# A change to a kernel

A Trainium2 kernel in raw Bass. Each change is traced through the code before it is run; then its result is given, and at the end why.

## The inputs

From the reference program:

~~~python
D_MODEL = 1024
BATCH = 1
SEQ = 512
DEPTH = 2
N_MEM = 256
GRID_W = 64
EPS = 1e-6
FOURIER_GROUPS = 4
FOURIER_GROUP_DIM = D_MODEL // 8
FOURIER_WIDTH = FOURIER_GROUPS * FOURIER_GROUP_DIM
NA_HEADS = 4
NA_HEAD_DIM = D_MODEL // 8
NA_WIDTH = NA_HEADS * NA_HEAD_DIM
NA_KH = 8
NA_KW = 16
AB_IN_WIDTH = FOURIER_WIDTH + 3 * NA_WIDTH
AB_OUT_WIDTH = FOURIER_WIDTH + NA_WIDTH
CONV_WIDTH = 3
XA_HEADS = 4
XA_HEAD_DIM = D_MODEL // XA_HEADS
D_FF = 2 * D_MODEL
N_EVEN = (DEPTH + 1) // 2
N_ODD = DEPTH // 2
DEPTH_2 = 1
RET_HEADS = 8
RET_DK = 64
RET_DV = 128
DN_HEADS = 8
DN_DK = 128
DN_DV = 128
CHUNK = 128
SHORT_CONV = 4
FFN_CONV = 3
D_FF_2 = 2816
ROPE_BASE = 10000.0
GN_EPS = 1e-5
RET_QK = RET_HEADS * RET_DK
RET_V = RET_HEADS * RET_DV
DN_QK = DN_HEADS * DN_DK
DN_V = DN_HEADS * DN_DV
SPLITS = (RET_QK, RET_QK, RET_V, RET_V, DN_QK, DN_QK, DN_V, DN_V, DN_HEADS, DN_HEADS, D_MODEL, D_MODEL)
D_IN = sum(SPLITS)
DN_CONV_CH = 2 * DN_QK + DN_V
def setup_inputs(seed=0):
    out = dict(first_inputs(seed))
    for name, value in second_inputs(seed + 1).items():
        if name != "x":
            out[name + "_2"] = value
    return out
def setup_inputs(seed=0):
    import zlib
    import numpy as np
    out = dict(_drawn_inputs(seed))
    spreads = {}
    factors = {'rpb': 8.0,
     'ffn_conv_b': 2.687,
     'ret_norm_g_2': 3.455,
     'dn_norm_g_2': 3.848,
     'ffn_conv_b_2': 8.0}
    for name, (base, spread) in spreads.items():
        noise = np.random.default_rng([zlib.crc32(name.encode()), seed]).standard_normal(out[name].shape)
        drawn = base * np.exp(spread * noise) if base else spread * noise
        out[name] = __import__('jax').numpy.asarray(drawn.astype(out[name].dtype))
    for name, factor in factors.items():
        out[name] = (out[name] * factor).astype(out[name].dtype)
    return out
~~~

## The kernel

This version passes the check below. Parts that the changes do not touch are left out, as marked.

~~~python
from contextlib import ExitStack
import concourse.bass as bass
import numpy as np
from concourse import mybir
F32 = mybir.dt.float32
F32R = mybir.dt.float32r
ACT = mybir.ActivationFunctionType
ALU = mybir.AluOpType
AX = mybir.AxisListType
P = 128
D = 1024
KT = D // P
T = 512
# ... lines 14 to 18 left out
RING = 5
LEAD = RING - 1
KB = 1024
NA_H = 4
# ... lines 23 to 32 left out
DN_H = 8
NCH = T // P
# ... lines 35 to 59 left out
def program(nc, ins, out):
    ctx = ExitStack()
    with ctx:
        def sb(name, shape, dt=F32):
            return ctx.enter_context(nc.sbuf_tensor(name, shape, dt))
        def sem(name):
            return ctx.enter_context(nc.semaphore(name))
# ... lines 67 to 73 left out
        R = sb("R", [P, T])
# ... lines 75 to 85 left out
        ps = ctx.enter_context(nc.psum_tensor("ps", [P, 8, T], F32))
        def at(name, kb, shape, dt=F32):
            return nc.alloc_sbuf_tensor_at(name, shape, dt, offset=a0 + int(kb * KB))
        ident = cst[:, CONSTS["ident"], :]
        ones = cst[:, CONSTS["ones"], :]
        def by_column(ap):
            return bass.AP(ap.tensor, ap.offset + P - 1, [list(ap.ap[0]), [-1, ROWS], [P, NCH], [-ROWS, NA_Q]])
# ... lines 93 to 96 left out
        def in_rows(ap):
            return ap.rearrange("p (i t j) -> p i t j", i=ROWS, t=NCH)
# ... lines 99 to 104 left out
        def by_parity(ap):
            return ap.rearrange("p (u two) -> p two u", two=2)
        def pcol(name, i=0, n=1):
            c = PARAM_COLS[name][0] + i
            return par[:, c:c + n]
        HID = at("HID", 0, [P, BIG_SLOTS, T], F32R)
        Y0, SCR, TL = 0, 32, 88
        YH = HID[:, 0:KT, :]
        YL = HID[:, KT:2 * KT, :]
        XP = at("XP", 0, [P, KT, T])
        Q = at("Q", SCR, [P, NA_H, T])
        K = at("K", SCR + 8, [P, NA_H, T])
        V = at("V", SCR + 16, [P, NCH, NA_H * P])
        ZC = at("ZC", SCR + 24, [P, NA_H, 4 * P])
        FE = at("FE", SCR + 32, [P, NA_H, 5, P])
        FC = at("FC", SCR + 42, [P, 4, T // 2])
        AB = at("AB", SCR + 46, [P, 2, NA_H, T // 2])
        GC = at("GC", TL + 14, [P, 2 * P])
# ... lines 123 to 130 stand in the diff
        VX = at("VX", TL + 8, [P, 2, D])
        M = at("M", TL + 16, [P, KT, NMEM])
        ML = at("ML", TL + 16, [P, KT, NMEM], F32R)
        MH = at("MH", TL + 26, [P, KT, NMEM], F32R)
        QX = at("QX", SCR, [P, KT, T])
        PX = at("PX", SCR + 16, [P, 2, NCH, NMEM])
        PTX = at("PTX", SCR + 24, [P, 2, 2, T])
        MSQ = at("MSQ", SCR, [P, KT, NMEM])
        MACC = at("MACC", SCR + 8, [P, NMEM])
        MLN = at("MLN", SCR + 9, [P, NMEM])
        MR = at("MR", SCR + 10, [P, NMEM])
        F1 = 64
        GP = at("GP", F1, [P, 2, T + 2])
        CV = at("CV", F1 + 4.5, [P, 2, T])
        EG = at("EG", F1 + 8.5, [P, 2, T])
        UU = at("UU", F1 + 12.5, [P, 2, T])
        HF = at("HF", F1 + 16.5, [P, 2, T])
        CS = at("CS", SCR, [P, 4, T])
        VP = at("VP", SCR + 8, [P, 4, T + 2])
        CVC = at("CVC", SCR + 17, [P, 4, T])
        TY = at("TY", SCR + 25, [P, 4, T])
        ACC2, SQ2 = at("ACC2", TL, [P, T]), at("SQ2", TL + 2, [P, T])
        RQ = at("RQ", SCR, [P, 4, T])
        RK = at("RK", SCR + 8, [P, 4, T])
        RV = at("RV", SCR + 16, [P, NCH, RET_H * P])
        RO = at("RO", SCR + 32, [P, RET_H, T])
# ... lines 157 to 167 left out
        TG = at("TG", SCR, [P, KT, T])
# ... lines 169 to 206 left out
        phases = [("in0", W["w_in_ab"][0], KT, cols(*range(0, 2048, UC))),
                  ("out0", W["w_out_ab"][0], KT, cols(0, UC))]
# ... lines 209 to 229 left out
        first, count = {}, {}
# ... lines 231 to 258 left out
        out_stored = sem("out_stored")
        h_upd = sem("h_upd")
        sq_done = sem("sq_done")
        x_hi = sem("x_hi")
        x_lo = sem("x_lo")
        acc_done = sem("acc_done")
        st_done = sem("st_done")
        ln_done = sem("ln_done")
        r_done = sem("r_done")
        lnc_done, rc_done = sem("lnc_done"), sem("rc_done")
        in0_z = sem("in0_z")
        fold_done = sem("fold_done")
        vc_done = sem("vc_done")
        f1_done = sem("f1_done")
        f1_out = sem("f1_out")
# ... lines 274 to 280 stand in the diff
        kv_out = sem("kv_out")
        q_out = sem("q_out")
        xa_s, xa_mx, xa_nm, xa_exp, xa_rr, xa_p, xa_t, xa_pt, xa_pv, xa_hi, xa_lo = [
            sem(f"xa_{x}") for x in ("s", "mx", "nm", "exp", "rr", "p", "t", "pt", "pv", "hi", "lo")]
        ffn_dve = sem("ffn_dve")
        ffn_act = sem("ffn_act")
        cm_dve = sem("cm_dve")
        cm_act = sem("cm_act")
        pad_zero = sem("pad_zero")
        pad_d = sem("pad_d")
        t_loaded = sem("t_loaded")
        l_loaded = sem("l_loaded")
        rqk_out, rv_out, rot_done, rot_out = [sem(x) for x in ("rqk_out", "rv_out", "rot_done", "rot_out")]
        ret_s, ret_sc, ret_dec, ret_o, ret_sq, ret_v, ret_ln, ret_rn, ret_ro = [
            sem(f"ret_{x}") for x in ("s", "sc", "dec", "o", "sq", "v", "ln", "rn", "ro")]
# ... lines 296 to 316 left out
        RPS = ["out0", "wo0", "down0", "out1", "wo1", "down1", "wo2", "down2"]
        rp_index = {n: i for i, n in enumerate(RPS)}
        gain_after = {"out0": "xa0", "wo0": "ffn0", "down0": "mix1", "out1": "xa1", "wo1": "ffn1", "down1": None,
# ... lines 320 to 327 left out
        rows_dram = nc.dram_tensor("rows_dram", (2, DN_H, T), F32, kind="Internal").ap()
# ... lines 329 to 335 left out
        def _(sp):
# ... lines 337 to 350 left out
            for name, mat, nk, groups in phases:
                u0, per = first[name], nk // 2
                if name == "rqk":
                    sp.wait_ge(h_upd, KT * (rp_index["wo1"] + 1))
                    for tab, src in ((COS, "rot_cos"), (SIN, "rot_sin"), (AGE, "age")):
                        sp.dma_start(tab[:, :], ins[src]).then_inc(t_loaded, 16)
# ... lines 357 to 372 left out
                for g in range(len(groups)):
# ... lines 374 to 377 left out
                    for k in range(per):
# ... lines 379 to 382 left out
                        if name == "out0" and (g, k) == (0, per - 1):
                            sp.wait_ge(f1_done, NA_H)
# ... lines 385 to 391 left out
                    if name == "in0" and g == 1:
# ... lines 393 to 395 left out
                        for tab, src in ((BE[:, :, :, :, :, :], "bias_edge"), (BI[:, :, :, :, :], "bias_inner")):
                            sp.dma_start(tab, ins[src]).then_inc(b_loaded, 16)
# ... lines 398 to 403 left out
        def _(pool):
            nc.gpsimd.memset(eps_c[:, 0:1], EPS)
            nc.gpsimd.memset(eps_c[:, 1:2], GN_EPS).then_inc(pad_zero, 1)
            def lo(u):
                s = u % RING
                pool.wait_ge(hi_done, u)
                nc.gpsimd.tensor_tensor(w_lo[:, s, :, :], w_raw[:, s, :, :], w_hi[:, s, :, :].bitcast(F32),
                                        ALU.subtract).then_inc(lo_done, 1)
            for j in range(2):
                pool.wait_ge(w0_hi, j + 1)
                nc.gpsimd.tensor_tensor(w_lo[:, 0, j, :], w_raw[:, 0, j, :], w_hi[:, 0, j, :].bitcast(F32),
                                        ALU.subtract).then_inc(lo_done if j else w0_lo, 1)
            early = first["out0"]
            for u in range(1, early):
                lo(u)
            pool.wait_ge(b_loaded, 32)
            def keep(tab, base, sign):
                nc.gpsimd.affine_select(out=tab, in_=tab, compare_op=ALU.is_ge, fill=-1e30, base=base,
                                        pattern=[[0, NA_H], [0, ROWS], [sign * 8, 8]],
                                        channel_multiplier=sign).then_inc(b2_sel, 1)
            def from_column(tab, x0, low):
                keep(tab, 8 * (x0 - low), 1)
            def to_column(tab, x0, high):
                keep(tab, 8 * (high - x0) + 7, -1)
            from_column(BE[:, :, 0, 0, :, :], 0, 7)
            to_column(BE[:, :, 0, 2, :, :], 16, 22)
            from_column(BE[:, :, 1, 0, :, :], 0, 15)
            to_column(BE[:, :, 1, 2, :, :], 16, 30)
            from_column(BI[:, :, 3, :, :], 0, 15)
# ... lines 433 to 438 stand in the diff
        def _(act):
            state = {"split": 0}
            def split(u):
                s = u % RING
                act.wait_ge(w_loaded[s], load_value[u])
                nc.scalar.activation(w_hi[:, s, :, :], w_raw[:, s, :, :], ACT.Copy).then_inc(hi_done, 1)
            def split_to(end):
                while state["split"] < min(end, n_units):
                    split(state["split"])
                    state["split"] += 1
            def norm_inputs(j, c, gain):
                nc.scalar.activation(ACC[:, :] if c == 0 else SQ[:, :], H[:, c, :], ACT.Square).then_inc(sq_done, 1)
                if gain is None:
                    if c >= 2:
# ... lines 453 to 457 left out
                nc.scalar.activation(XH[:, c, :], H[:, c, :], ACT.Copy, scale=gain_of(gain, c)).then_inc(x_hi, 1)
            def residual(name):
                j = rp_index[name]
                for g in range(2):
                    split_to(first[name] + count[name] // 2 * (g + 1) + LEAD)
                    for c in range(4 * g, 4 * g + 4):
                        act.wait_ge(h_upd, KT * j + c + 1)
                        if c >= 2:
                            act.wait_ge(acc_done, 7 * (j + 1) + c - 1)
                        norm_inputs(j + 1, c, gain_after[name])
            def rms(name, columns=False):
                n = norm_of[name]
                if name in first:
                    split_to(first[name] + (1 if name.startswith("up") else 3) + LEAD)
# ... lines 472 to 489 left out
            for c in range(KT):
# ... lines 491 to 494 left out
                nc.scalar.activation(XH[:, c, :], XP[:, c, :], ACT.Copy, scale=gain_of("mix0", c)).then_inc(x_hi, 1)
                if c == 0:
                    act.wait_ge(w0_loaded, 16)
                    nc.scalar.activation(w_hi[:, 0, 0, :], w_raw[:, 0, 0, :], ACT.Copy).then_inc(w0_hi, 1)
                elif c == 1:
                    act.wait_ge(w_loaded[0], 16)
                    nc.scalar.activation(w_hi[:, 0, 1, :], w_raw[:, 0, 1, :], ACT.Copy).then_inc(w0_hi, 1)
                if c >= 2:
                    act.wait_ge(acc_done, c - 1)
                nc.scalar.activation(ACC[:, :] if c == 0 else SQ[:, :], XP[:, c, :], ACT.Square).then_inc(sq_done, 1)
                if c % 2:
                    split_to(min(c // 2 + 2, RING))
            act.wait_ge(c_loaded, 32)
            rms("in0")
            split_to(first["in0"] + count["in0"] + LEAD)
# ... lines 510 to 522 stand in the diff
                    act.wait_ge(na_t, s - 1)
                w = NA_WIDE[s % 2]
                for k in range(2):
                    i = 2 * s + k
                    nc.scalar.activation(PR[:, s % 2, k * w:(k + 1) * w], S[:, s % 2, k * w:(k + 1) * w], ACT.Exp,
                                         bias=sm[:, i:i + 1], scale=-1.0,
                                         accum_out=sm[:, 16 + i:17 + i]).then_inc(na_exp, 1)
            def na_probs(s):
                act.wait_ge(na_t, s + 1)
                if s >= 2:
                    act.wait_ge(na_pv, s - 1)
                n = 3 + s % 2
                nc.scalar.activation(PT[:, s % 2, 0:n, :], ps[:, 2 + s % 2, 0:n * P].rearrange("p (k q) -> p k q", q=P),
# ... lines 536 to 553 stand in the diff
                    split_to(u0 + 4 * g + 4 + LEAD)
                    act.wait_ge(w_used, u0 + 4 * g + 4)
                    b = 4 * (g % 2)
                    if g < 2:
                        nc.scalar.activation(KX[:, 4 * g:4 * g + 4, :], ps[:, b:b + 4, 0:NMEM], ACT.Copy).then_inc(kv_out, 1)
                    else:
                        nc.scalar.activation(VX[:, :, (g - 2) * T:(g - 1) * T], ps[:, b:b + 2, :], ACT.Copy).then_inc(kv_out, 1)
            def cross(l):
                def xe(h):
                    n = 4 * l + h
                    act.wait_ge(xa_nm, n + 1)
                    if h >= 2:
                        act.wait_ge(xa_t, n - 1)
                    for t in range(NCH):
                        b = 2 * (h % 2) + t // 2
# ... lines 569 to 573 left out
                def out_hi(h):
                    act.wait_ge(xa_pv, 4 * l + h + 1)
                    b = 4 + 2 * (h % 2)
                    nc.scalar.activation(YH[:, 2 * h:2 * h + 2, :], ps[:, b:b + 2, :], ACT.Copy).then_inc(xa_hi, 1)
                def probs_t(h):
# ... lines 579 to 582 left out
                    nc.scalar.activation(PTX[:, h % 2, :, :], ps[:, b:b + 2, :], ACT.Copy).then_inc(xa_pt, 1)
# ... lines 584 to 586 left out
            def ffn(l):
# ... lines 588 to 591 left out
                for g in range(ng):
                    split_to(u0 + 4 * g + 4 + LEAD)
# ... lines 594 to 597 left out
                    split_to(u0 + 4 * g + 5 + LEAD)
                    act.wait_ge(ffn_dve, g * FD + nd + 9)
                    nc.scalar.activation(HID[:, 2 * g:2 * g + 2, :], HF[:, :, :], ACT.Copy).then_inc(ffn_act, 1)
            def conv_mixer():
                u0 = first["in1"]
                for q in range(2):
                    for g in range(3):
                        split_to(u0 + 4 * (3 * q + g + 1) + LEAD)
                    act.wait_ge(cm_dve, 18 * q + 17)
                    nc.scalar.activation(YH[:, 4 * q:4 * q + 4, :], TY[:, :, :], ACT.Copy).then_inc(cm_act, 1)
            split_to(first["out0"] + 3 + LEAD)
# ... lines 609 to 613 left out
            nc.scalar.activation(MH[:, :, :], M[:, :, :], ACT.Copy).then_inc(m_hi, 1)
            residual("out0")
            for l in range(2):
                if l == 1:
                    rms("in1")
                    conv_mixer()
                    residual("out1")
                kv_evac(l)
                rms(f"q{l}")
                split_to(first[f"q{l}"] + count[f"q{l}"] + LEAD)
                cross(l)
                residual(f"wo{l}")
# ... lines 626 to 629 left out
                residual(f"down{l}")
            def retention():
# ... lines 632 to 635 left out
                half = P // 4
                for b, x in enumerate((RQ, RK)):
                    split_to(first["rqk"] + 4 * (b + 1) + LEAD)
# ... lines 639 to 641 left out
                    for i in range(4):
                        o = i ^ 1
                        moved = nc.scalar.activation(RT[o * half:(o + 1) * half, :, :], x[i * half:(i + 1) * half, :, :],
                                                     ACT.Copy, scale=-1.0 if i % 2 else 1.0)
                    moved.then_inc(rot_done, 1)
                split_to(first["rv"] + 4 + LEAD)
# ... lines 648 to 650 left out
                for g in range(2):
                    split_to(first["rgate"] + 4 * (g + 1) + LEAD)
# ... lines 653 to 668 left out
            def decay_rows():
# ... lines 670 to 686 left out
                nc.scalar.activation(TC[:, :, :, :], ps[:, 1, 0:4 * NCH * DN_H].rearrange("p (a n h) -> p a n h", a=4, n=NCH),
                                     ACT.Copy).then_inc(ab_act, 1)
            def spread(i):
                act.wait_ge(rows_saved, 32)
                src = bass.AP(rows_dram.tensor, 2 * i * T, [[0, P], [DN_H * T, 2], [T, 2], [1, T]])
                nc.scalar.dma_start(GB[:, :, :, :], src).then_inc(gb_loaded, 16)
            def delta(q):
# ... lines 694 to 709 left out
                split_to(u0 + 4 + LEAD)
                silu(0, VB)
                split_to(u0 + 8 + LEAD)
                silu(1, QN)
                square(0, QN, SQq)
                split_to(u0 + 12 + LEAD)
# ... lines 716 to 718 left out
                split_to(u0 + 16 + LEAD)
                inverse_norm(1, LNk)
                for pr in range(2):
# ... lines 722 to 733 left out
                    for dst, bank, a in ((KD, 2, 3), (VB, 3, 0)):
                        for p in range(2):
                            h, hh = m + p, 2 * pr + p
                            act.wait_ge(dp_tr, m + p + 1)
                            for c in range(NCH):
                                last = nc.scalar.activation(dst[:, hh, c * P:(c + 1) * P],
                                                            ps[:, pb(p) + bank, c * P:(c + 1) * P], ACT.Copy,
                                                            scale=TC[:, a, c, h:h + 1])
                            last.then_inc(dp_kv, 1)
                for n in range(NCH):
                    for hh in range(4):
                        act.wait_ge(sc_vn, 16 * q + 4 * n + hh + 1)
                        nc.scalar.activation(VS[:, hh, :], ps[:, hh, P:2 * P], ACT.Copy).then_inc(sc_vc, 1)
                act.wait_ge(sc_o, q + 1)
                nc.scalar.activation(SQo[:, :, :], ps[:, 4:8, :], ACT.Square).then_inc(do_sq, 1)
                nc.scalar.activation(DO[:, 4 * q:4 * q + 4, :], ps[:, 4:8, :], ACT.Copy).then_inc(do_sq, 1)
                split_to(first["dvqk1" if q == 0 else "dz"] + 3 + LEAD)
# ... lines 751 to 755 left out
            def ffn2():
                u0, ng = first["up2"], FF2 // 256
                for g in range(ng):
                    split_to(u0 + 4 * g + 5 + LEAD)
# ... lines 760 to 762 left out
                    nc.scalar.activation(HID[:, 2 * g:2 * g + 2, :], HF2[:, :, :], ACT.Copy).then_inc(up2_act, 1)
            def block2():
                rms("rqk")
                for i, (dst, src) in enumerate(((LNT[:, :], SQ[:, :]), (LNC[:, :], sm[:, 108:112]))):
# ... lines 767 to 769 left out
                    nc.scalar.activation(dst, src, ACT.Ln, bias=eps_c[:, 0:1]).then_inc(bn_act, 1)
                for i, (dst, src) in enumerate(((SQ[:, :], LNT[:, :]), (sm[:, 108:112], LNC[:, :]))):
                    act.wait_ge(bn_act, i + 1)
                    nc.scalar.activation(dst, src, ACT.Exp, scale=-0.5).then_inc(bn_act, 1)
                retention()
                for g in range(2):
                    act.wait_ge(rg_dve, 2 * g + 3)
                    nc.scalar.activation(YH[:, 4 * g:4 * g + 4, :], TG[:, 4 * g:4 * g + 4, :], ACT.Copy).then_inc(rg_act, 1)
                for g in range(2):
                    split_to(first["gater"] + 4 * (g + 1) + LEAD)
# ... lines 780 to 782 left out
                split_to(first["dab"] + 1 + LEAD)
# ... lines 784 to 787 left out
                for g in range(2):
                    split_to(first["dz"] + 4 * (g + 1) + LEAD)
# ... lines 790 to 792 left out
                    nc.scalar.activation(YH[:, 4 * g:4 * g + 4, :], DO[:, 4 * g:4 * g + 4, :], ACT.Copy).then_inc(dz_act, 1)
# ... lines 794 to 797 left out
                for g in range(2):
                    split_to(first["dnbr"] + 4 * (g + 1) + LEAD)
                    act.wait_ge(dn_dve, 3 * g + 2)
                    nc.scalar.activation(NH[:, 4 * g:4 * g + 4, :], MG[:, 4 * g:4 * g + 4, :], ACT.Copy).then_inc(dn_act, 1)
                residual("wo2")
                rms("up2")
                ffn2()
                residual("down2")
# ... lines 806 to 808 left out
        def _(pe):
            def products(u, k, bank, x_hi_t, x_lo_t, tokens_out, start, stop):
                slot = u % RING
                pe.wait_ge(lo_done, u + 1)
                for m in range(4):
                    for j in range(2):
                        kt = 2 * k + j
                        for n in range(3):
                            wt = w_lo[:, slot, j, :] if n == 2 else w_hi[:, slot, j, :]
                            xt = x_lo_t[:, kt, :] if n == 1 else x_hi_t[:, kt, :]
# ... lines 819 to 825 left out
            def group(u0, units, bank, xh, xl, ready=None, tokens_out=False, after=None):
                for k in range(units):
                    if ready is not None:
                        for kt in (2 * k, 2 * k + 1):
                            for s, v in ready(kt):
                                pe.wait_ge(s, v)
                    products(u0 + k, k, bank, xh, xl, tokens_out, k == 0, k == units - 1)
                    if after is not None and k == 2:
                        after()
# ... lines 835 to 852 left out
            def x_ready(name):
                before = {"up0": "wo0", "up1": "wo1", "up2": "wo2", "in1": "down0", "rqk": "down1"}.get(name)
                first_half = [(h_upd, KT * rp_index[before] + 4)] if before else []
                return lambda kt: (first_half if kt == 0 else []) + [(x_lo, KT * norm_of[name] + kt + 1)]
# ... lines 857 to 873 left out
            for k in range(1, 4):
                for kt in (2 * k, 2 * k + 1):
                    pe.wait_ge(x_lo, kt + 1)
# ... lines 877 to 881 left out
            stat_read("in0")
            group(u0 + 4, 4, 4, XH, XL)
            pe.wait_ge(in0_z, 1)
            group(u0 + 8, 4, 0, XH, XL)
            pe.wait_ge(in0_z, 2)
            group(u0 + 12, 4, 4, XH, XL, tokens_out=True)
            pe.wait_ge(f_loaded, 32)
            pe.wait_ge(in0_z, 3)
            pe.wait_ge(fold_done, 12)
            for g in range(NA_H):
                for i in range(4):
                    mm = nc.tensor.matmul(ps[:, g, i * P:(i + 1) * P], FE[:, g, i, :], GC[:, (i % 2) * P:(i % 2 + 1) * P],
                                          start=True, stop=i != 1)
                    if i == 1:
# ... lines 896 to 903 stand in the diff
                                          start=i % 2 == 0, stop=i % 2 == 1)
                mm.then_inc(f2_done, 1)
            def scores(s):
# ... lines 907 to 912 stand in the diff
                                              K[:, h, 64 * b0:64 * b0 + 192], start=True, stop=True)
                else:
                    for k, t in enumerate((1, 2)):
                        near = K[:, h, P * t:P * (t + 1)]
                        far = bass.AP(near.tensor, near.offset + P, [list(near.ap[0]), [-192, 2], [1, 64]])
                        for n, keys in enumerate((near, far)):
                            mm = nc.tensor.matmul(ps[:, 1, k * 256 + n * P:k * 256 + (n + 1) * P], Q[:, h, t * P:(t + 1) * P],
                                                  keys, start=True, stop=True)
                mm.then_inc(na_s, 1)
            def transposes(s):
# ... lines 923 to 928 stand in the diff
            def values(s):
                h = s // 2
# ... lines 931 to 937 stand in the diff
                else:
                    parts = ((1, V[:, 1, hc], 0, VC[:, 1, hc], 1), (2, V[:, 2, hc], 2, VC[:, 2, hc], 3))
                for t, v0, c0, v1, c1 in parts:
                    nc.tensor.matmul(ps[:, 4 + h, t * P:(t + 1) * P], v0, PT[:, s % 2, c0, :], start=True, stop=False)
                    mm = nc.tensor.matmul(ps[:, 4 + h, t * P:(t + 1) * P], v1, PT[:, s % 2, c1, :], start=False, stop=True)
# ... lines 943 to 954 stand in the diff
                group(u, units, 0, xh, xl, ready, after=after)
                if after is not None:
                    pe.wait_ge(m_ln, 1)
                group(u + units, units, 4, xh, xl)
            def mem_stat():
                pe.wait_ge(m_acc, 1)
                nc.tensor.matmul(ps[:, MEM_BANK, 0:NMEM], ones, MACC[:, :], start=True, stop=True).then_inc(m_st, 1)
            def kv(l):
                u0 = first[f"kv{l}"]
                rp = KT * (rp_index[f"out{l}"] + 1)
                pe.wait_ge(m_done, 2)
                for g in range(4):
                    if g < 2:
                        pe.wait_ge(h_upd, rp - 4 + 4 * g)
# ... lines 969 to 971 left out
                    for k in range(4):
# ... lines 973 to 975 left out
                        for m in range(4 if g < 2 else 2):
                            for j in range(2):
                                kt = 2 * k + j
                                for n in range(3):
                                    wt = w_lo[:, s, j, :] if n == 2 else w_hi[:, s, j, :]
                                    xt = ML[:, kt, :] if n == 1 else MH[:, kt, :]
                                    begin, end = kt == 0 and n == 0, kt == KT - 1 and n == 2
# ... lines 983 to 1024 left out
            def ffn(l):
                name = f"up{l}"
                u0, ng = first[name], FF1 // 256
                nd = FD * ng * l
                group(u0, 4, 0, XH, XL, x_ready(name), after=stats(name))
                stat_read(name)
                group(u0 + 4, 4, 4, XH, XL)
                for g in range(2, ng):
                    pe.wait_ge(ffn_dve, nd + FD * (g - 2) + 8)
                    group(u0 + 4 * g, 4, 4 * (g % 2), XH, XL)
                u0 = first[f"down{l}"]
                nf = FF1 // P
                pe.wait_ge(ffn_dve, nd + FD * (ng - 2) + 8)
                group(u0, nf // 2, 0, HID[:, 0:nf, :], HID[:, nf:2 * nf, :],
                      lambda kt: [(ffn_dve, nd + FD * (kt // 2 + 1))])
                group(u0 + nf // 2, nf // 2, 4, HID[:, 0:nf, :], HID[:, nf:2 * nf, :])
# ... lines 1041 to 1047 stand in the diff
                        if g == 0:
                            group(u0, 4, 0, XH, XL, x_ready("in1"), after=stats("in1"))
                            stat_read("in1")
                        else:
                            if g >= 2:
                                pe.wait_ge(cm_dve, 18 * ((g - 2) // 3) + (1, 2, 16)[(g - 2) % 3])
                            group(u0 + 4 * g, 4, 4 * (g % 2), XH, XL)
                    pe.wait_ge(cm_dve, 18 + 16)
                    residual("out1", 4, YH, YL, lambda kt: [(cm_dve, 18 * (kt // 4) + 18)])
                kv(l)
                pe.wait_ge(kv_out, 4 * l + 3)
                u0 = first[f"q{l}"]
                group(u0, 4, 0, XH, XL, x_ready(f"q{l}"), after=stats(f"q{l}", [(kv_out, 4 * l + 4)]))
                stat_read(f"q{l}")
                group(u0 + 4, 4, 4, XH, XL)
                cross(l)
                residual(f"wo{l}", 4, YH, YL, lambda kt: [(xa_lo, 4 * l + kt // 2 + 1)])
# ... lines 1065 to 1107 left out
            def delta(q):
# ... lines 1109 to 1113 left out
                group(u0, 4, bv, XH, XL, after=decay_columns if q == 0 else out_stats(0))
# ... lines 1115 to 1223 left out
            def ffn2():
                u0, ng = first["up2"], FF2 // 256
                group(u0, 4, 0, XH, XL, x_ready("up2"), after=stats("up2"))
# ... lines 1227 to 1234 left out
                ready = lambda kt: [(up2_dve, FD2 * (kt // 2 + 1))]
# ... lines 1236 to 1240 left out
                for m in range(4):
                    for k in (nk - 2, nk - 1):
                        s = (u1 + k) % RING
                        pe.wait_ge(lo_done, u1 + k + 1)
                        for j in range(2):
                            kt = 2 * k + j
                            for n in range(3):
                                wt = (w_lo if n == 2 else w_hi)[:, s, j, m * P:(m + 1) * P]
                                mm = nc.tensor.matmul(ps[:, m, :], wt, (hl if n == 1 else hh)[:, kt, :],
# ... lines 1250 to 1257 left out
            def pair(name, freed, xh=XH, xl=XL, ready=None, after=None):
                for g in range(2):
                    for s, v in freed[g]:
                        pe.wait_ge(s, v)
                    group(first[name] + 4 * g, 4, 4 * g, xh, xl, ready, after=after if g == 0 else None)
            def block2():
                u0 = first["rqk"]
                group(u0, 4, 0, XH, XL, x_ready("rqk"), after=stats("rqk"))
# ... lines 1266 to 1273 left out
                pair("retbr", [[(gr_dve, 1)], [(gr_dve, 2)]], YH, YL, lambda kt: [(rg_dve, 2 * (kt // 4) + 4)])
# ... lines 1275 to 1279 left out
                for kt in range(KT):
                    for n, (a, b) in enumerate(((hi, XH), (hi, XL), (lo, XH))):
                        mm = nc.tensor.matmul(ps[:, 0, :], a[:, kt, :], b[:, kt, :], start=kt == 0 and n == 0,
                                              stop=kt == KT - 1 and n == 2)
# ... lines 1284 to 1286 left out
                pair("dz", [[], [(do_ln, 2)]], after=out_stats(1))
                pair("dnbr", [[(dz_dve, 1)], [(dz_dve, 4)]], YH, YL, lambda kt: [(dz_dve, 3 * (kt // 4) + 3)])
                pair("wo2", [[(dn_dve, 1)], [(dn_dve, 4)]], NH, NL, lambda kt: [(dn_dve, 3 * (kt // 4) + 3)])
# ... lines 1290 to 1293 left out
        def _(dve):
# ... lines 1295 to 1301 left out
            def norm_inputs(j, c, gain):
# ... lines 1303 to 1312 left out
                nc.vector.scalar_tensor_tensor(out=XL[:, c, :], in0=H[:, c, :], scalar=gain_of(gain, c),
                                               in1=XH[:, c, :].bitcast(F32), op0=ALU.mult,
                                               op1=ALU.subtract).then_inc(x_lo, 1)
            def residual(name, flip=0):
                j = rp_index[name]
                by_row = name == "down2"
                for g in range(2):
                    if not (by_row and g):
                        dve.wait_ge(w_used, first[name] + count[name] // 2 * (g + 1))
                    for c in range(4 * g, 4 * g + 4):
                        if by_row and g:
                            dve.wait_ge(row_done, c - 3)
                        nc.vector.tensor_tensor(H[:, c, :], ps[:, (c + flip) % 8, :], H[:, c, :],
                                                ALU.add).then_inc(h_upd, 1)
                        if c > 4 * g:
                            norm_inputs(j + 1, c - 1, gain_after[name])
                    if not (by_row and g):
                        norm_inputs(j + 1, 4 * g + 3, gain_after[name])
            nc.vector.memset(LNT[:, 0:2 * P], 0.0).then_inc(warm_zero, 1)
            nc.vector.memset(VC[64:P, 0, :], 0.0).then_inc(vc_done, 1)
            nc.vector.memset(VC[0:64, 3, :], 0.0).then_inc(vc_done, 1)
            dve.wait_ge(g_loaded, 16)
            for c in range(KT):
# ... lines 1336 to 1340 left out
                nc.vector.scalar_tensor_tensor(out=XL[:, c, :], in0=XP[:, c, :], scalar=gain_of("mix0", c),
                                               in1=XH[:, c, :].bitcast(F32), op0=ALU.mult,
                                               op1=ALU.subtract).then_inc(x_lo, 1)
# ... lines 1344 to 1348 left out
            def fold():
                half = T // 2
                dve.wait_ge(in0_z, 1)
                a, b = AB[:, 0, :, :], AB[:, 1, :, :]
                nc.vector.tensor_tensor(a, Z[:, :, 0:half], Z[:, :, half:T], ALU.add).then_inc(fold_done, 1)
                nc.vector.tensor_tensor(b, Z[:, :, 0:half], Z[:, :, half:T], ALU.subtract).then_inc(fold_done, 1)
# ... lines 1355 to 1357 left out
                for i, (x, op) in enumerate(((a, ALU.add), (a, ALU.subtract), (b, ALU.subtract), (b, ALU.add))):
# ... lines 1359 to 1364 left out
            for g, dst in enumerate((Z, Q, K)):
                dve.wait_ge(w_used, u0 + 4 * g + 4)
                b = 4 * (g % 2)
                if dst is Z:
                    for g2 in range(NA_H):
                        done = nc.vector.tensor_tensor(natural(Z[:, g2, :]), blocks(ps[:, b + g2, :]), blocks(R[:, :]), ALU.mult)
                    done.then_inc(in0_z, 1)
                    fold()
                elif dst is Q:
                    for h in range(NA_H):
                        for side in range(2):
                            done = nc.vector.tensor_tensor(reversed_half(Q[:, h, :], side), block_half(ps[:, b + h, :], side),
                                                           block_half(R[:, :], side), ALU.mult)
                    done.then_inc(in0_z, 1)
                else:
                    nc.vector.tensor_tensor(K[:, :, :], ps[:, b:b + 4, :], over(R[:, :], 4), ALU.mult).then_inc(in0_z, 1)
# ... lines 1381 to 1390 stand in the diff
                if s >= 2:
                    dve.wait_ge(na_exp, 2 * (s - 1))
                got = ps[:, s % 2, 0:2 * w].rearrange("p (k x) -> p k x", k=2)
                into = S[:, s % 2, 0:2 * w].rearrange("p (k x) -> p k x", k=2)
                if s % 2:
                    bias = over(BI[:, h, :, :, :].rearrange("p b r c -> p (b r c)"), 2)
                else:
                    bias = BE[:, h, :, :, :, :].rearrange("p k b r c -> p k (b r c)")
                nc.vector.scalar_tensor_tensor(out=into, in0=got, scalar=-SCALE_NA, in1=bias,
                                               op0=ALU.mult, op1=ALU.subtract).then_inc(na_add, 1)
                dve.wait_ge(na_add, s + 1)
                nc.vector.tensor_reduce(sm[:, 2 * s:2 * s + 2], into, AX.X, ALU.min).then_inc(na_mn, 1)
            def na_norm(s):
                w = NA_WIDE[s % 2]
                dve.wait_ge(na_exp, 2 * s + 2)
                nc.vector.reciprocal(sm[:, 32 + 2 * s:34 + 2 * s], sm[:, 16 + 2 * s:18 + 2 * s]).then_inc(na_rr, 1)
                dve.wait_ge(na_rr, s + 1)
                part = PR[:, s % 2, 0:2 * w].rearrange("p (k x) -> p k x", k=2)
# ... lines 1409 to 1429 stand in the diff
                                                    in1=MR[:, :], op0=ALU.mult, op1=ALU.mult)
            mm.then_inc(m_done, 1)
            dve.wait_ge(m_hi, 1)
            nc.vector.tensor_tensor(ML[:, :, :], M[:, :, :], MH[:, :, :].bitcast(F32), ALU.subtract).then_inc(m_done, 1)
            def cross(l):
                u0 = first[f"q{l}"]
                for g in range(2):
                    dve.wait_ge(r_done, norm_of[f"q{l}"] + 1)
                    dve.wait_ge(w_used, u0 + 4 * g + 4)
                    nc.vector.tensor_tensor(QX[:, 4 * g:4 * g + 4, :], ps[:, 4 * g:4 * g + 4, :], over(R[:, :], 4),
                                            ALU.mult).then_inc(q_out, 1)
                def mx(h):
                    n = 4 * l + h
                    dve.wait_ge(xa_s, n + 1)
                    b = 2 * (h % 2)
# ... lines 1445 to 1452 left out
                def out_lo(h):
                    dve.wait_ge(xa_hi, 4 * l + h + 1)
                    b = 4 + 2 * (h % 2)
                    nc.vector.tensor_tensor(YL[:, 2 * h:2 * h + 2, :], ps[:, b:b + 2, :],
                                            YH[:, 2 * h:2 * h + 2, :].bitcast(F32), ALU.subtract).then_inc(xa_lo, 1)
# ... lines 1458 to 1469 left out
            def ffn(l):
# ... lines 1471 to 1474 left out
                def group(g, bank):
# ... lines 1476 to 1499 left out
                    nc.vector.tensor_tensor(HID[:, 2 * g + nf:2 * g + nf + 2, :], HF[:, :, :],
                                            HID[:, 2 * g:2 * g + 2, :].bitcast(F32),
                                            ALU.subtract).then_inc(ffn_dve, 1)
# ... lines 1503 to 1508 left out
            def conv_mixer():
# ... lines 1510 to 1514 left out
                for q in range(2):
# ... lines 1516 to 1544 left out
                    nc.vector.tensor_tensor(YL[:, 4 * q:4 * q + 4, :], TY[:, :, :],
                                            YH[:, 4 * q:4 * q + 4, :].bitcast(F32), ALU.subtract).then_inc(cm_dve, 1)
            dve.wait_ge(h_loaded, 16)
            residual("out0")
            for l in range(2):
                if l == 1:
                    conv_mixer()
                    residual("out1")
                cross(l)
                residual(f"wo{l}")
                ffn(l)
                residual(f"down{l}")
# ... lines 1557 to 1615 left out
            def decay_rows():
# ... lines 1617 to 1636 left out
                for n in range(NCH):
                    c = slice(n * P, (n + 1) * P)
                    nc.vector.tensor_scalar(EGL[:, c], GR[:, c], GR[:, (n + 1) * P - 1:(n + 1) * P], -1.0,
                                            ALU.subtract, ALU.mult).then_inc(ab_dve, 1)
# ... lines 1641 to 1643 left out
            def delta(q):
# ... lines 1645 to 1684 left out
                for pr in range(2):
                    m = 4 * q + 2 * pr
                    n0 = 14 * (2 * q + pr)
                    for p in range(2):
# ... lines 1689 to 1694 left out
                        nc.vector.tensor_tensor(chunks(DL[:, p, :]), chunks(GB[:, 0, p, :]), column(1, h),
                                                ALU.subtract).then_inc(dp_dve, 1)
# ... lines 1697 to 1724 left out
                    for li, b in enumerate(LEVELS[1:]):
# ... lines 1726 to 1729 left out
                        for p in range(2):
# ... lines 1731 to 1736 left out
                            nc.vector.tensor_tensor(MT[:, hh, :], MT[:, hh, :], ps[:, pb(p) + 3, :],
                                                    ALU.subtract).then_inc(lv_dve, 1)
# ... lines 1739 to 1741 left out
                            elif b == 32:
                                nc.vector.tensor_tensor(MM[:, p, :], MM[:, p, :], ps[:, pb(p) + 1, :],
                                                        ALU.subtract).then_inc(lv_dve, 1)
# ... lines 1745 to 1769 left out
            def ffn2():
# ... lines 1771 to 1775 left out
                def group(g, bank):
# ... lines 1777 to 1797 left out
                    nc.vector.tensor_tensor(HID[:, 2 * g + nf:2 * g + nf + 2, :], HF2[:, :, :],
                                            HID[:, 2 * g:2 * g + 2, :].bitcast(F32),
                                            ALU.subtract).then_inc(up2_dve, 1)
# ... lines 1801 to 1821 left out
            def block2():
                between()
                retention()
                for g in range(2):
# ... lines 1826 to 1829 left out
                    nc.vector.tensor_tensor(YL[:, part, :], TG[:, part, :], YH[:, part, :].bitcast(F32),
                                            ALU.subtract).then_inc(rg_dve, 1)
# ... lines 1832 to 1842 left out
                for g in range(2):
# ... lines 1844 to 1851 left out
                    nc.vector.tensor_tensor(YL[:, part, :], DO[:, part, :], YH[:, part, :].bitcast(F32),
                                            ALU.subtract).then_inc(dz_dve, 1)
                for g in range(2):
# ... lines 1855 to 1866 left out
                    nc.vector.tensor_tensor(NL[:, part, :], MG[:, part, :], NH[:, part, :].bitcast(F32),
                                            ALU.subtract).then_inc(dn_dve, 1)
                dve.wait_ge(h_back, 16)
                residual("wo2")
                ffn2()
                residual("down2", flip=4)
# ... lines 1873 to 1877 left out
def shape_constants():
    c = {}
    ident = np.eye(P)
    half = P // 4
# ... lines 1882 to 1885 left out
    inv = 10000.0 ** (-np.arange(half, dtype=np.float32) * 2 / (2 * half))
    ang = (np.arange(T, dtype=np.float32)[None, :] * inv.astype(np.float32)[m % half][:, None]).astype(np.float32)
# ... lines 1888 to 1906 left out
def windowed(rpb, width, first):
# ... lines 1908 to 1912 left out
    tab = tab.reshape(NA_H, P, ROWS, width // 8, 8)
# ... lines 1914 to 1960 left out
~~~

## The check

Each version is built for the chip and then run in the instruction-level simulator with its race detector on. The run must end, and the outputs must be finite and agree with the reference within bounds. A version can fail by a data race, a semaphore race, a deadlock, NaN or inf, wrong values, a read of memory that it has not written, or a refusal by the build. The simulator fills memory that was never written with NaN and refuses most reads of bytes that still belong to an earlier tile. The race detector takes semaphore waits and drains, with what follows from them, as order. Queue order serves between TensorE's matmuls and transposes, except in the row-tile case below; on another engine it does not order a compute instruction's write after an earlier compute instruction's read, whatever the distance. It also counts as data races, when nothing orders them, two engines on one PSUM bank and 32-partition quadrant, reads included; two matmuls from different row tiles of one tiling mode into one bank and quadrant; and two Pool instructions in which different Q7 cores both read or both write the same 16 partitions, the cores being counted from each operand's start partition. A wait on an engine's compute instruction covers its earlier compute instructions. Most reads of SBUF or PSUM bytes last written under another tensor's name are refused, padding included.

## Change 1, to the kernel above

~~~diff
--- before.py
+++ after.py
@@ -123,8 +123,8 @@
         BE = at("BE", TL, [P, NA_H, 2, 3, ROWS, 8])
         BI = at("BI", TL + 6, [P, NA_H, 4, ROWS, 8])
         Z = at("Z", TL + 16, [P, NA_H, T])
-        S = at("S", SCR + 24, [P, 2, T])
-        PR = at("PR", SCR + 28, [P, 2, T])
+        S = at("S", SCR + 36, [P, 2, T])
+        PR = at("PR", SCR + 46, [P, 2, T])
         PT = at("PT", SCR + 32, [P, 2, NCH, P])
         VC = at("VC", TL + 26, [P, 4, NA_H * P])
         KX = at("KX", TL, [P, KT, NMEM])
@@ -274,7 +274,8 @@
         f2_done = sem("f2_done")
         na_s, na_add, na_mn, na_exp, na_rr, na_p, na_t, na_pt, na_pv = [
             sem(f"na_{x}") for x in ("s", "add", "mn", "exp", "rr", "p", "t", "pt", "pv")]
-        y0_hi, y0_lo = sem("y0_hi"), sem("y0_lo")
+        f2_hi, f2_lo = sem("f2_hi"), sem("f2_lo")
+        na_hi, na_lo = sem("na_hi"), sem("na_lo")
         b2_sel = sem("b2_sel")
         m_sq, m_acc, m_st, m_ln, m_r, m_hi, m_done = [
             sem(f"m_{x}") for x in ("sq", "acc", "st", "ln", "r", "hi", "done")]
@@ -433,6 +434,14 @@
             from_column(BI[:, :, 0, :, :], 8, 15)
             to_column(BI[:, :, 1, :, :], 16, 30)
             to_column(BI[:, :, 2, :, :], 24, 30)
+            pool.wait_ge(in0_z, 7)
+            for tile, src in ((0, 1), (1, 2), (2, 3)):
+                nc.gpsimd.tensor_copy(VC[0:64, tile, :], V[0:64, src, :]).then_inc(vc_done, 1)
+            pool.wait_ge(b2_sel, 8)
+            pool.wait_ge(vc_done, 5)
+            for tile, src in ((1, 0), (2, 1), (3, 2)):
+                nc.gpsimd.tensor_copy(VC[64:P, tile, :], V[64:P, src, :]).then_inc(vc_done, 1)
+            pool.wait_ge(vc_done, 8)
             for u in range(early, n_units):
                 lo(u)
         @block.scalar
@@ -510,13 +519,10 @@
             for g in range(NA_H):
                 act.wait_ge(f1_done, g + 1)
                 nc.scalar.activation(ZC[:, g, :], ps[:, g, :], ACT.Copy).then_inc(f1_out, 1)
-            act.wait_ge(in0_z, 7)
-            for half, tile, src in ((0, 0, 1), (64, 3, 2), (0, 1, 2), (64, 1, 0), (0, 2, 3), (64, 2, 1)):
-                nc.scalar.activation(VC[half:half + 64, tile, :], V[half:half + 64, src, :], ACT.Copy).then_inc(vc_done, 1)
-            for g in range(NA_H):
+            def fourier_out(g):
                 act.wait_ge(f2_done, g + 1)
                 nc.scalar.activation(by_parity(YH[:, g, :]), ps[:, 4 + g, :].rearrange("p (two u) -> p two u", two=2),
-                                     ACT.Copy).then_inc(y0_hi, 1)
+                                     ACT.Copy).then_inc(f2_hi, 1)
             def na_e(s):
                 act.wait_ge(na_mn, s + 1)
                 if s >= 2:
@@ -536,18 +542,24 @@
                                      ACT.Copy).then_inc(na_pt, 1)
             def na_out(h):
                 act.wait_ge(na_pv, 2 * h + 2)
-                nc.scalar.activation(in_rows(YH[:, NA_H + h, :]), by_column(ps[:, 4 + h, :]), ACT.Copy).then_inc(y0_hi, 1)
+                nc.scalar.activation(in_rows(YH[:, NA_H + h, :]), by_column(ps[:, 4 + h, :]), ACT.Copy).then_inc(na_hi, 1)
             na_e(0)
+            fourier_out(0)
             for s in range(2 * NA_H):
                 if s + 1 < 2 * NA_H:
                     na_e(s + 1)
+                if s == 0:
+                    fourier_out(1)
                 na_probs(s)
+                if s in (1, 2):
+                    fourier_out(s + 1)
                 if s >= 3 and s % 2:
                     na_out(s // 2 - 1)
+            split_to(first["out0"] + 1 + LEAD)
+            na_out(NA_H - 1)
             act.wait_ge(m_loaded, 16)
             act.wait_ge(na_s, 2 * NA_H)
             nc.scalar.activation(MSQ[:, :, :], M[:, :, :], ACT.Square).then_inc(m_sq, 1)
-            na_out(NA_H - 1)
             def kv_evac(l):
                 u0 = first[f"kv{l}"]
                 for g in range(4):
@@ -896,8 +908,10 @@
                         mm = nc.tensor.matmul(ps[:, g, P:2 * P], FE[:, g, 4, :], GC[:, 0:P], start=False, stop=True)
                 mm.then_inc(f1_done, 1)
             pe.wait_ge(in0_z, 7)
-            for g in range(NA_H):
+            def fourier(g):
                 pe.wait_ge(f1_out, g + 1)
+                if g == 0:
+                    pe.wait_ge(in0_z, 7)
                 for i in range(4):
                     half = slice((i // 2) * (T // 2), (i // 2 + 1) * (T // 2))
                     mm = nc.tensor.matmul(ps[:, 4 + g, half], ZC[:, g, i * P:(i + 1) * P], FC[:, i, :],
@@ -907,6 +921,8 @@
                 h = s // 2
                 if s >= 2:
                     pe.wait_ge(na_add, s - 1)
+                else:
+                    pe.wait_ge(f1_out, s + 1)
                 if s % 2 == 0:
                     for k, (t, b0) in enumerate(((0, 0), (3, 5))):
                         mm = nc.tensor.matmul(ps[:, 0, k * 192:(k + 1) * 192], Q[:, h, t * P:(t + 1) * P],
@@ -923,6 +939,8 @@
                 pe.wait_ge(na_p, s + 1)
                 if s >= 2:
                     pe.wait_ge(na_pt, s - 1)
+                else:
+                    pe.wait_ge(f1_out, 3 + s)
                 for k in range(3 + s % 2):
                     mm = nc.tensor.transpose(ps[:, 2 + s % 2, k * P:(k + 1) * P], PR[:, s % 2, k * P:(k + 1) * P], ident)
                 mm.then_inc(na_t, 1)
@@ -931,7 +949,7 @@
                 hc = slice(h * P, (h + 1) * P)
                 pe.wait_ge(na_pt, s + 1)
                 if s % 2 == 0:
-                    pe.wait_ge(y0_lo, h + 1)
+                    pe.wait_ge(f2_lo, h + 1)
                     if s == 0:
                         pe.wait_ge(vc_done, 8)
                     parts = ((0, V[:, 0, hc], 0, VC[:, 0, hc], 1), (3, V[:, 3, hc], 2, VC[:, 3, hc], 1))
@@ -943,12 +961,17 @@
                 mm.then_inc(na_pv, 1)
             scores(0)
             scores(1)
+            fourier(0)
+            fourier(1)
+            scores(2)
             for s in range(2 * NA_H):
+                if 1 <= s and s + 2 < 2 * NA_H:
+                    scores(s + 2)
                 transposes(s)
-                if s + 2 < 2 * NA_H:
-                    scores(s + 2)
                 if s:
                     values(s - 1)
+                if s < 2:
+                    fourier(s + 2)
             values(2 * NA_H - 1)
             def residual(name, units, xh, xl, ready, after=None):
                 u = first[name]
@@ -1041,7 +1064,8 @@
             for l in range(2):
                 if l == 0:
                     pe.wait_ge(na_pt, 2 * NA_H)
-                    residual("out0", 4, YH, YL, lambda kt: [(y0_lo, 8)], after=mem_stat)
+                    residual("out0", 4, YH, YL, lambda kt: [(f2_lo, kt + 1) if kt < NA_H else (na_lo, kt - NA_H + 1)],
+                             after=mem_stat)
                 else:
                     u0 = first["in1"]
                     for g in range(6):
@@ -1381,10 +1405,10 @@
             dve.wait_ge(w_used, u0 + 16)
             for t in range(NCH):
                 nc.vector.tensor_scalar(V[:, t, :], ps[:, 4 + t, :], RC[:, t:t + 1], None, ALU.mult).then_inc(in0_z, 1)
-            for g in range(NA_H):
-                dve.wait_ge(y0_hi, g + 1)
+            def fourier_lo(g):
+                dve.wait_ge(f2_hi, g + 1)
                 nc.vector.tensor_tensor(by_parity(YL[:, g, :]), ps[:, 4 + g, :].rearrange("p (two u) -> p two u", two=2),
-                                        by_parity(YH[:, g, :].bitcast(F32)), ALU.subtract).then_inc(y0_lo, 1)
+                                        by_parity(YH[:, g, :].bitcast(F32)), ALU.subtract).then_inc(f2_lo, 1)
             def na_a(s):
                 h, w = s // 2, NA_WIDE[s % 2]
                 dve.wait_ge(na_s, s + 1)
@@ -1409,21 +1433,23 @@
                 nc.vector.tensor_tensor(part, part, sm[:, 32 + 2 * s:34 + 2 * s].unsqueeze(2).broadcast_to([P, 2, w]),
                                         ALU.mult).then_inc(na_p, 1)
             def na_out(h):
-                dve.wait_ge(y0_hi, NA_H + h + 1)
+                dve.wait_ge(na_hi, h + 1)
                 nc.vector.tensor_tensor(in_rows(YL[:, NA_H + h, :]), by_column(ps[:, 4 + h, :]),
-                                        in_rows(YH[:, NA_H + h, :].bitcast(F32)), ALU.subtract).then_inc(y0_lo, 1)
+                                        in_rows(YH[:, NA_H + h, :].bitcast(F32)), ALU.subtract).then_inc(na_lo, 1)
             dve.wait_ge(b2_sel, 8)
             na_a(0)
             for s in range(2 * NA_H):
                 if s + 1 < 2 * NA_H:
                     na_a(s + 1)
+                if s < NA_H:
+                    fourier_lo(s)
                 na_norm(s)
                 if s >= 4 and s % 2 == 0:
                     na_out(s // 2 - 2)
             na_out(NA_H - 2)
+            na_out(NA_H - 1)
             dve.wait_ge(m_sq, 1)
             nc.vector.tensor_reduce(MACC[:, :], MSQ[:, :, :].rearrange("p k t -> p t k"), AX.X, ALU.add).then_inc(m_acc, 1)
-            na_out(NA_H - 1)
             dve.wait_ge(m_r, 1)
             for k in range(KT):
                 mm = nc.vector.scalar_tensor_tensor(out=M[:, k, :], in0=M[:, k, :], scalar=pcol("mem", k),
~~~

### Trace

1. The hunks, in order.
   - S moves to SCR+36 and PR to SCR+46.
   - y0_hi/y0_lo become f2_hi/f2_lo and na_hi/na_lo.
   - Pool gains six VC copies, with waits on in0_z, b2_sel and vc_done.
   - ACT loses the VC copies and its `in0_z, 7` wait; its Fourier evacuation becomes `fourier_out(g)`, spread through the NA loop.
   - ACT gains a split_to, and `na_out(NA_H - 1)` moves ahead of MSQ.
   - PE's `fourier(g)` is interleaved, and scores and transposes gain f1_out waits for s < 2.
   - values waits on f2_lo; out0 readiness becomes per kt.
   - DVE's `fourier_lo` enters the loop, and `na_out(3)` precedes MACC.

2. Addresses in KiB. Q is 32-40, K 40-48, V 48-56, ZC 56-64, FE 64-74, FC 74-78, AB 78-86, PT 64-68. S becomes 68-72 (inside FE) and PR 78-82 (inside AB). Both used to lie on ZC, which is now read later, beside live S and PR. FC, which fourier still reads, overlaps neither.

3. Can S overwrite FE while PE reads it? na_a(0) writes S after `dve.wait_ge(na_s, s + 1)`. scores(0) follows every FE matmul on PE, and a wait on it covers those. PT, at 64-68, is written after na_t, later still.

4. Can PR overwrite AB in use? The printed fold lines write AB on DVE; part of its second stage is left out, but PE waits `fold_done, 12` before the F1 matmuls. ACT writes PR after na_mn 1, a later DVE instruction that itself followed na_s. That is ordered. S and PR are written over the same widths as they are read (2·192 = 384 = 3·128, and 512 for odd s), so no byte is read under an older name.

5. Reuse of S slot 0: na_a(2) waits na_exp 2, and na_e(0) waited na_mn 1, so both the reduce's read and the exp's read are finished. PR slot 0: na_e(2) keeps its wait on na_t 1, seen in the kernel's unchanged line `act.wait_ge(na_t, s - 1)`.

6. Banks 0-3. F1 output there is copied by ACT to ZC. scores(0) writes bank 0 after f1_out 1, scores(1) bank 1 after f1_out 2. transposes(0) writes bank 2 after f1_out 3, transposes(1) bank 3 after f1_out 4. scores(2) takes bank 0 after na_add 1. The PSUM page of the Trainium skill says engines must be kept apart by bank and quadrant; each pair here has a wait.

7. Banks 4-7. V's evacuation raises in0_z to 7, and PE waits that before any fourier. Bank 4+g then goes fourier(g), ACT after f2_done g+1, DVE after f2_hi g+1, values(2g) after f2_lo g+1, ACT na_out after na_pv 2g+2, DVE after na_hi g+1. It is a chain. In fourier, i=2 restarts only after half 0 is complete, so clearing the bank's bits costs nothing.

8. Does the interleaving deadlock?
   - PE: scores 0, 1, fourier 0, 1, scores 2, then T0, fourier 2, scores 3, T1, values 0, fourier 3, scores 4, T2, values 1.
   - ACT: e0, fo0, e1, fo1, probs0, e2, probs1, fo2, e3, probs2, fo3, e4, probs3, na_out0.
   - DVE: a0, a1, fl0, norm0, a2, fl1, norm1, a3, fl2, norm2, a4, fl3, norm3.

   T0 needs norm0, which needs fl0 (fo0, fourier 0) and e0: available. probs0 needs T0. e2 needs a2, which needs scores 2, placed before T0, and norm0. T1 needs norm1, which needs fl1 (fo1) and e1: available. fo2 needs fourier 2, after T0. T2 needs norm2, hence fl2 from fo2, which ACT issues before e3.

9. Middle and last trips. probs2 needs na_pv 1, and values 0 precedes T2. fo3 needs fourier 3, at the end of PE's s=1. T3 needs fl3 from fo3, which needs probs2 after T2: all earlier. DVE's na_out(1) at s=6 needs na_hi 2, from ACT at s=5 after values 3 (PE s=4). values 7 needs probs7, then ACT na_out(3) at na_pv 8. No cycle appears.

10. Pool copies. The pairs (tile, src) match the removed ACT list: low halves 0←1, 1←2, 2←3; high halves 1←0, 2←1, 3←2. With the two memset halves every VC byte is written. Operands are SBUF fp32, and input and output start on the same partition. V is complete at in0_z 7.

11. Do different Q7 cores meet on the same partitions? The low copies use cores 0-3 on partitions 0-63, as the full-width ops do. The high copies, counted from partition 64, use cores 0-3 where the selects used 4-7. They sit behind `pool.wait_ge(b2_sel, 8)`, which counts exactly eight keeps, and `vc_done, 5`. The following lo() calls, full width, sit behind `vc_done, 8`. The GPSIMD page of the Trainium skill says consecutive Pool instructions are no barrier, and these waits supply one.

12. Is `vc_done, 5` ambiguous? Before it only DVE's two memsets and Pool's three low copies can increment, so all five are needed. Eight is the full total. Each other new semaphore has a single incrementing engine.

13. Can Pool's wait stall V's production? lo() for units 1 to 15 is issued before the waits, and in0 consumes only units up to 15. b_loaded was already awaited there.

14. The new split_to: first["out0"] is 16, so it ends at 21 and adds unit 20, slot 0. That slot held unit 15, finished in in0. The exact SP slot wait is left out; unit 20's load is the first of out0's second group, behind unit 19's f1_done, already met. No printed dependency on na_out(3) appears.

15. Out0 readiness. kt 0-3 wait f2_lo kt+1, kt 4-7 wait na_lo kt-3; each low part follows its high part. Banks 0-3: `na_pt, 8` implies na_p 8, hence na_a(7)'s reads. Banks 4-7: kt=7 waits na_lo 4 before the second group.

16. mem_stat now fires at k=2, when only na_lo 2 is awaited. MEM_BANK's value is left out, so could it hit na_out(3)'s bank? `pe.wait_ge(m_acc, 1)` names the DVE reduce, which now follows `na_out(NA_H - 1)`, so every read of banks 4-7 is covered. The moved line closes this.

17. MSQ over Q waits na_s 8, MACC over K follows m_sq, and MH over VC follows ACT's na_pv 8 wait in na_out(3). ACT's lost in0_z 7 wait is carried by f2_done. Any use of the y0 names in unseen lines cannot be checked.

18. Weighing: no fault was found. The riskiest new access is mem_stat's bank write before na_lo 4, closed by m_acc following na_out(3); next are the upper-half Pool copies, closed by b2_sel 8 and vc_done 5. The forecast is that it passes, with residual doubt in the left-out SP and fold lines.

Verdict before the run: it passes the check (chance of passing: 87 in 100).

### Result

The version passed the check.

## Why change 1 passed

A near version failed with a data race:

~~~text
RaceCondition: Serialization hazard (Pool instruction with Q7 core 4 reading SBUF partitions 64-79 then Pool instruction with Q7 core 0 reading SBUF partitions 64-79): the earlier instruction is Pool instruction #32 and engine Pool is only synchronized with Pool instructions through #24 when the current instruction issues; two Q7 cores both reading, or both writing, the same 16 SBUF partitions at the same time can corrupt data and hang the Pool engine (seen on trn2 hardware). Make the Pool engine wait for the earlier instruction's completion before it issues the current one.
Earlier instruction:
[cut]
~~~

From that version to this one:

~~~diff
--- before.py
+++ after.py
@@ -436,6 +436,11 @@
             to_column(BI[:, :, 2, :, :], 24, 30)
             pool.wait_ge(in0_z, 7)
-            for half, tile, src in ((0, 0, 1), (64, 3, 2), (0, 1, 2), (64, 1, 0), (0, 2, 3), (64, 2, 1)):
-                nc.gpsimd.tensor_copy(VC[half:half + 64, tile, :], V[half:half + 64, src, :]).then_inc(vc_done, 1)
+            for tile, src in ((0, 1), (1, 2), (2, 3)):
+                nc.gpsimd.tensor_copy(VC[0:64, tile, :], V[0:64, src, :]).then_inc(vc_done, 1)
+            pool.wait_ge(b2_sel, 8)
+            pool.wait_ge(vc_done, 5)
+            for tile, src in ((1, 0), (2, 1), (3, 2)):
+                nc.gpsimd.tensor_copy(VC[64:P, tile, :], V[64:P, src, :]).then_inc(vc_done, 1)
+            pool.wait_ge(vc_done, 8)
             for u in range(early, n_units):
                 lo(u)
~~~

The place most easily broken is Pool's new block of VC copies. The settled counting takes Q7 cores from the operand's start partition, so `V[64:P, src, :]` is read by cores 0-3, while the full-width selects and `lo()` read partitions 64-127 with cores 4-7. The checker's stated rule counts two cores reading the same 16 partitions as a race, and the GPSIMD page says consecutive Pool instructions are no barrier.

In the near version the message shows core 4, then core 0, reading partitions 64-79, with Pool synchronized only through #24 and the earlier instruction being #32. Its removed loop placed upper-half copies after `in0_z, 7` alone. The message is cut before naming the pair; the earlier one is likely the last of the eight selects (25 to 32), the later one the first upper-half copy.

This version first runs the lower-half copies, whose cores 0-3 match the full-width map, then executes `pool.wait_ge(b2_sel, 8)`. Eight `keep` calls are printed, so the wait covers them all. After the upper-half copies, `pool.wait_ge(vc_done, 8)` holds back the full-width `lo(u)`: two memsets plus six copies make eight. Removing only that last wait was not run. The simulator's pass does not settle the chip.

The trace in hindsight. Step 11 decided it: it found that the upper-half copies run on cores 0-3 where the selects used 4-7, and closed this with `b2_sel, 8` and the following `lo()` with `vc_done, 8`. Step 18 ranked it second, behind the bank write of `mem_stat`, which step 16 closed by the moved `na_out(NA_H - 1)`. 

Steps 4, 14 and 17 rested in part on left-out fold lines, SP slot waits and possible uses of the old y0 names; step 16 left MEM_BANK's value open but closed every bank it could name. The pass settles these doubts for the checked run.

To carry over. When copies that start at partition 64 move onto Pool beside full-width Pool instructions, count the Q7 cores from each operand's start partition, and check for a completion wait on both sides of the copies.
